# A change to a kernel

A Trainium2 kernel in Tile. Each change is traced through the code before it is run; then its result is given, and at the end why.

## The inputs

From the reference program:

~~~python
D_MODEL = 1024
BATCH = 1
SEQ = 512
DEPTH = 1
N_META = 16
EPS = 1e-6
ATT_HEADS = 8
ATT_HEAD_DIM = 64
ATT_WIDTH = ATT_HEADS * ATT_HEAD_DIM
Q_BLOCK = 128
HGRN_HEADS = 8
HGRN_K = 128
HGRN_V = 128
HGRN_KEY_WIDTH = HGRN_HEADS * HGRN_K
HGRN_WIDTH = HGRN_HEADS * HGRN_V
HGRN_CHUNK = 64
N_GROUPS = 4
EXPERTS_PER_GROUP = 8
N_EXPERTS = N_GROUPS * EXPERTS_PER_GROUP
TOP_K = 2
EXPERT_FF = 512
MOE_BLOCK = 128
IN_SIZES = (ATT_WIDTH, ATT_WIDTH, ATT_WIDTH, ATT_HEADS, HGRN_KEY_WIDTH, HGRN_KEY_WIDTH, HGRN_WIDTH, HGRN_WIDTH, D_MODEL, D_MODEL)
IN_WIDTH = sum(IN_SIZES)
kernel_name = 'hybrid_fox_hgrn2_hier_moe_block'
_drawn_inputs = setup_inputs
def setup_inputs(seed: int = 0) -> dict:
    key = jax.random.key(seed)
    ks = jax.random.split(key, 18)
    n = jax.random.normal
    f32 = jnp.float32
    return {
        'x': n(ks[0], (BATCH, SEQ, D_MODEL), f32),
        'meta_tokens': n(ks[1], (N_META, D_MODEL), f32),
        'norm_mix_w': 1.0 + 0.02 * n(ks[2], (DEPTH, D_MODEL), f32),
        'w_in': n(ks[3], (DEPTH, D_MODEL, IN_WIDTH), f32) * D_MODEL ** -0.5,
        'attn_forget_b': 3.0 + 0.5 * n(ks[4], (DEPTH, ATT_HEADS), f32),
        'hgrn_lb_logits': 0.1 * n(ks[5], (DEPTH + 1, HGRN_KEY_WIDTH), f32),
        'hgrn_norm_w': 1.0 + 0.02 * n(ks[6], (DEPTH, HGRN_V), f32),
        'w_attn_out': n(ks[7], (DEPTH, ATT_WIDTH, D_MODEL), f32) * ATT_WIDTH ** -0.5,
        'w_hgrn_out': n(ks[8], (DEPTH, HGRN_WIDTH, D_MODEL), f32) * HGRN_WIDTH ** -0.5,
        'w_o': n(ks[9], (DEPTH, D_MODEL, D_MODEL), f32) * D_MODEL ** -0.5,
        'norm_ffn_w': 1.0 + 0.02 * n(ks[10], (DEPTH, D_MODEL), f32),
        'w_router_group': n(ks[11], (DEPTH, D_MODEL, N_GROUPS), f32) * D_MODEL ** -0.5,
        'b_router_group': 0.01 * n(ks[12], (DEPTH, N_GROUPS), f32),
        'w_router_expert': n(ks[13], (DEPTH, D_MODEL, N_EXPERTS), f32) * D_MODEL ** -0.5,
        'b_router_expert': 0.01 * n(ks[14], (DEPTH, N_EXPERTS), f32),
        'w_expert_in': n(ks[15], (DEPTH, N_EXPERTS, D_MODEL, 2 * EXPERT_FF), f32) * D_MODEL ** -0.5,
        'w_expert_out': n(ks[16], (DEPTH, N_EXPERTS, EXPERT_FF, D_MODEL), f32) * EXPERT_FF ** -0.5,
        'norm_final_w': 1.0 + 0.02 * n(ks[17], (D_MODEL,), f32),
    }
def setup_inputs(seed=0):
    import zlib
    import numpy as np
    out = dict(_drawn_inputs(seed))
    spreads = {}
    factors = {'norm_mix_w': 2.969,
     'hgrn_norm_w': 16.431,
     'b_router_group': 26.597,
     'b_router_expert': 27.175,
     'norm_final_w': 8.239,
     'norm_ffn_w': 5.762}
    for name, (base, spread) in spreads.items():
        noise = np.random.default_rng([zlib.crc32(name.encode()), seed]).standard_normal(out[name].shape)
        drawn = base * np.exp(spread * noise) if base else spread * noise
        out[name] = jnp.asarray(drawn.astype(out[name].dtype))
    for name, factor in factors.items():
        out[name] = (out[name] * factor).astype(out[name].dtype)
    return out
~~~

## The kernel

This version passes the check below. Parts that the changes do not touch are left out, as marked.

~~~python
from contextlib import ExitStack
from itertools import chain
import numpy as np
import concourse.bass as bass
import concourse.tile as tile
from concourse import mybir
F32 = mybir.dt.float32
F32R = mybir.dt.float32r
BF16 = mybir.dt.bfloat16
I32 = mybir.dt.int32
U32 = mybir.dt.uint32
AF = mybir.ActivationFunctionType
ALU = mybir.AluOpType
AX = mybir.AxisListType
PSUM = bass.MemoryType.PSUM
M = 16
S = 512
L = M + S
D = 1024
KD = D // 128
NB = S // 128
EPS = 1e-6
NEG = -1.0e30
FAR = float(np.exp(25.0))
SLOT = 4 * L
SLOTS = 16
STREAM = 5
PIECES = 10
KEEP = 4
NP = 16
RING = 15
AHEAD = 2
class Stage:
    def __init__(self):
        self.side = []
    def add(self, gen):
        self.side.append(gen)
    def step(self, n=1):
        for _ in range(n):
            if not self.side:
                return
            try:
                next(self.side[0])
            except StopIteration:
                self.side.pop(0)
    def drain(self):
        while self.side:
            self.step()
def hybrid_block(tc, I, out, dbg=None):
    nc = tc.nc
    V, A, G, T = nc.vector, nc.scalar, nc.gpsimd, nc.tensor
    ctx = ExitStack()
    with ctx:
        sb = ctx.enter_context(tc.tile_pool(name="sb", bufs=1))
        ps = ctx.enter_context(tc.tile_pool(name="ps", bufs=1, space=PSUM))
        ctx.enter_context(tc.manual_schedule(engines={mybir.EngineType.SP}))
        def st(shape, dt=F32, tag=None, bufs=1, name=None):
            return sb.tile(shape, dt, tag=tag or name, bufs=bufs, name=name or tag)
        def slot(name, n=4, dt=F32, w=None, stream=False):
            t_ = sb.tile([128, SLOT], dt, tag="stream" if stream else "slot", bufs=STREAM if stream else SLOTS, name=name)
            w = w or {4: L, 2: 1024, 1: 2048}[n]
            return t_[:, :n * w].rearrange("p (n w) -> p n w", n=n)
        def piece(name, dt=F32, w=L, keep=False):
            return sb.tile([128, L], dt, tag="keep" if keep else "piece", bufs=KEEP if keep else PIECES, name=name)[:, :w]
        def bank(name, main=False):
            return ps.tile([128, 512], F32, tag="main" if main else "side", bufs=4, name=name)
        ident = st([128, 128], name="ident")
        io = piece("io", F32, 128)
        G.iota(io, pattern=[[1, 128]], base=0, channel_multiplier=-1, allow_small_or_imprecise_dtypes=True)
        V.tensor_scalar(ident, io, 0.0, None, op0=ALU.is_equal)
        mhalf = st([128, 8], name="mhalf")
        V.memset(mhalf, -0.5)
        ca, cc = slot("ca", 1)[:, 0], slot("cc", 1)[:, 0]
        used = {}
        def inside(c, n, dt=F32):
            o = used.get(id(c), 0)
            used[id(c)] = o + n
            return c[:, o:o + n].bitcast(dt)
        stage = Stage()
        state = {"n": 0}
        loads, tiles, made = [], [], {}
        def want(src, cols, parts):
            for o in parts:
                tiles.append((len(loads), o, min(parts[1] if len(parts) > 1 else cols, cols - o)))
            loads.append((src, cols))
        want(I["w_fa"], 1024, [0])
        for h in range(8):
            want(I["w_h"][2 * h], 2048, [0, 1024])
            want(I["w_h"][2 * h + 1], 2048, [0, 1024])
        for j in range(4):
            want(I["w_gh"][j], 2048, [0, 1024])
        for j in range(4):
            want(I["w_ho"][j], 2048, [0, 1024])
        for p in range(4):
            want(I["w_a"][p][:, :2048], 2048, [0, 1024])
            want(I["w_a"][p][:, 2048:], 1024, [0])
        for j in range(4):
            want(I["w_ga"][j], 2048, [0, 1024])
        for j in range(2):
            want(I["w_ao"][j], 2048, [0, 512, 1024, 1536])
        for n in range(2):
            for kk in range(2):
                want(I["w_o"][n, kk], 2048, [0, 1024])
        def fetch(i):
            if i < len(loads) and ("l", i) not in made:
                w = slot("w", 1, stream=True)[:, 0]
                nc.sync.dma_start(w[:, :loads[i][1]], loads[i][0])
                made["l", i] = w
        def cut(i):
            if i >= len(tiles) or ("s", i) in made:
                return
            li, o, c = tiles[i]
            fetch(li)
            w = made["l", li][:, o:o + c]
            ws = slot("ws", 2, F32R, stream=True)
            wh, wl = ws[:, 0, :c], ws[:, 1, :c]
            a = A.activation(wh, w, AF.Copy)
            b = V.tensor_tensor(wl, w, wh.bitcast(F32), op=ALU.subtract)
            if i < 2:
                tc.keep_in_program_order(a)
                tc.keep_in_program_order(b)
            made["s", i] = wh.rearrange("p (k c) -> p k c", c=128), wl.rearrange("p (k c) -> p k c", c=128)
        x2 = [slot(f"x{b}", 2) for b in range(2)]
        x = [x2[b // 2][:, b % 2] for b in range(NB)]
        xw = slot("xm", 2)
        xm = xw[:M, 0]
        nc.sync.dma_start(xm, I["meta"])
        nmw = xw[:, 1]
        nc.scalar.dma_start(nmw, I["norm_mix"].to_broadcast([128, D]))
        for b in range(NB):
            (nc.sync if b % 2 == 0 else nc.scalar).dma_start(x[b], I["x"][b * 128:(b + 1) * 128])
        fcol = st([128, 1], name="fcol")
        nc.sync.dma_start(fcol, I["fbias"])
        lbl = inside(cc, 16).rearrange("p (r h) -> p r h", r=2)
        nc.sync.dma_start(lbl, I["lbl"])
        hnw = st([128, 1], name="hnw")
        nc.sync.dma_start(hnw, I["hnw"])
        A.preload_act_table_set("natural_log_exp_and_others")
        uh = [slot(f"uh{i}", 4, F32R) for i in range(2)]
        ul = [slot(f"ul{i}", 4, F32R) for i in range(2)]
        def rms(src, n, scr):
            ss = st([128, 4], tag="ss", bufs=5, name="ss")
            for j in range(2):
                A.activation(scr[j], src[:, 512 * j:512 * j + 512], AF.Square, accum_out=ss[:n, j:j + 1])
            V.tensor_tensor(ss[:n, 2:3], ss[:n, 0:1], ss[:n, 1:2], op=ALU.add)
            V.tensor_scalar(ss[:n, 2:3], ss[:n, 2:3], 1.0 / D, EPS, op0=ALU.mult, op1=ALU.add)
            G.tensor_tensor(ss[:n, 3:4], ss[:n, 2:3], mhalf[:n, 0:1], op=ALU.pow)
            return ss[:n, 3:4]
        rows = {b: (M, xm, 0) if b < 0 else (128, x[b], M + 128 * b) for b in (0, 1, -1, 2, 3)}
        ys, rs_ = {}, {}
        for b, (n, src, c0) in rows.items():
            y = slot("y", 2)
            ys[b] = y[:, 0]
            G.tensor_tensor(ys[b][:n, 512:], src[:, 512:], nmw[:n, 512:], op=ALU.mult)
            rs_[b] = rms(src, n, [y[:n, 1, :512], y[:n, 1, 512:]])
        for b, (n, src, c0) in rows.items():
            y, r = ys[b], rs_[b]
            V.scalar_tensor_tensor(y[:n, :512], src[:, :512], r, nmw[:n, :512], op0=ALU.mult, op1=ALU.mult)
            A.activation(y[:n, 512:], y[:n, 512:], AF.Copy, scale=r)
            for i in range(2):
                pv = bank("pu").rearrange("p (k t) -> p k t", t=128)
                for k in range(4):
                    T.transpose(pv[:, k, :n], y[:n, 512 * i + 128 * k:512 * i + 128 * k + 128], ident[:n, :n])
                a, b_ = uh[i][:, :, c0:c0 + n], ul[i][:, :, c0:c0 + n]
                A.activation(a, pv[:, :, :n], AF.Copy)
                V.tensor_tensor(b_, pv[:, :, :n], a.bitcast(F32), op=ALU.subtract)
            if b == -1:
                cut(0)
        cut(0)
        cut(1)
        before = st([128, 128], BF16, name="before")
        V.tensor_scalar(before, io, 0.0, None, op0=ALU.is_gt)
        onesb = st([128, 128], BF16, name="onesb")
        V.memset(onesb, 1.0)
        ikey = st([128, 1], I32, name="ikey")
        for j in range(4):
            G.iota(ikey[32 * j:32 * j + 32], pattern=[[0, 1]], base=0, channel_multiplier=1)
        scr, scri = piece("scr"), piece("scri", I32)
        iq = scri[:, 0:32]
        G.iota(iq, pattern=[[1, 32]], base=0, channel_multiplier=0)
        key, keyi = scr[:, 320:328], scri[:, 192:200]
        qry = scr[:, 0:160].rearrange("p (j t) -> p j t", j=5)
        qryi = scri[:, 32:192].rearrange("p (j t) -> p j t", j=5)
        for j, sh in enumerate((0, 2, 3, 4, 5)):
            V.tensor_scalar(keyi[:, j:j + 1], ikey, sh, None, op0=ALU.logical_shift_right)
            V.tensor_copy(key[:, j:j + 1], keyi[:, j:j + 1])
            V.tensor_scalar(qryi[:, j], iq, sh, None, op0=ALU.logical_shift_right)
            V.tensor_copy(qry[:, j], qryi[:, j])
        mk = scr[:, 160:320].rearrange("p (j t) -> p j t", j=5)
        V.tensor_scalar(mk[:, 0], qry[:, 0], key[:, 0:1], None, op0=ALU.is_ge)
        V.tensor_scalar(mk[:, 1], qry[:, 1], key[:, 1:2], None, op0=ALU.is_equal)
        V.tensor_tensor(mk[:, 0], mk[:, 0], mk[:, 1], op=ALU.mult)
        for j in (1, 2, 3):
            V.tensor_scalar(mk[:, j], qry[:, j], key[:, j:j + 1], None, op0=ALU.is_gt)
            V.tensor_scalar(mk[:, 4], qry[:, j + 1], key[:, j + 1:j + 2], None, op0=ALU.is_equal)
            V.tensor_tensor(mk[:, j], mk[:, j], mk[:, 4], op=ALU.mult)
        m4c = inside(ca, 32 * NB, I32).rearrange("p (c t) -> p c t", c=NB)
        V.tensor_copy(m4c, mk[:, 0:1].to_broadcast([128, NB, 32]))
        mx_ = {}
        for j, w in ((1, 4), (2, 8), (3, 16)):
            mx_[w] = inside(ca, 16 * NB, I32).rearrange("p (c t) -> p c t", c=NB)
            V.tensor_copy(mx_[w].rearrange("p c (a t) -> p c a t", t=w),
                          mk[:, j].rearrange("p (a t) -> p a t", t=2 * w)[:, None, :, w:].to_broadcast([128, NB, 16 // w, w]))
        sel = inside(cc, 512, BF16).rearrange("p (h t) -> p h t", h=8)
        V.tensor_scalar(sel, qry[:, 0, 0:8, None].to_broadcast([128, 8, 128]), key[:, 0:1], -1.0,
                        op0=ALU.is_equal, op1=ALU.mult)
        identb = inside(cc, 64, BF16)
        V.tensor_copy(identb, ident)
        causal = inside(cc, 64, BF16)
        V.tensor_scalar(causal, io, 0.0, NEG, op0=ALU.is_gt, op1=ALU.mult)
        reset = inside(cc, L)
        V.memset(reset, 1.0)
        V.memset(reset[:, M:].rearrange("p (c t) -> p c t", c=NB)[:, :, 0:1], 0.0)
        zero1 = st([128, 1], name="zero1")
        V.memset(zero1, 0.0)
        def weights():
            i = state["n"]
            state["n"] += 1
            fetch(tiles[i][0])
            cut(i)
            if i + 1 < len(tiles):
                for j in range(AHEAD + 1):
                    fetch(tiles[i + 1][0] + j)
                cut(i + 1)
            return made.pop(("s", i))
        def mm3(p, wh, wl, mh, ml, nk, apart=False):
            for ii in ([[i] for i in range(len(p))] if apart else [range(len(p))]):
                for k in range(nk):
                    for j, (a, m) in enumerate(((wh, mh), (wh, ml), (wl, mh))):
                        for i in ii:
                            T.matmul(p[i], a[:, k], m(k, i), start=(k == 0 and j == 0), stop=(k == nk - 1 and j == 2))
                    stage.step()
        def proj(full):
            wh, wl = weights()
            if full:
                p = [bank("pj", True), bank("pk", True)]
                mm3([a[:, 0:264] for a in p], wh, wl, lambda k, i: uh[k // 4][:, k % 4, 264 * i:264 * i + 264],
                    lambda k, i: ul[k // 4][:, k % 4, 264 * i:264 * i + 264], KD, state["n"] <= 3)
                return [a[:, 0:264] for a in p]
            p = bank("pj", True)
            mm3([p], wh, wl, lambda k, i: uh[k // 4][:, k % 4, M:], lambda k, i: ul[k // 4][:, k % 4, M:], KD)
            return p
        def logistic(dst, src, floor=False):
            o = 0
            for p in src:
                A.activation(dst[:, o:o + p.shape[-1]], p, AF.Exp, scale=-1.0)
                o += p.shape[-1]
            V.tensor_scalar(dst, dst, FAR if floor else 2.0**63, None, op0=ALU.min)
            A.activation(dst, dst, AF.Ln, bias=1.0)
            A.activation(dst, dst, AF.Exp, scale=-1.0)
        def both(f, dst, src):
            for i in range(2):
                f(dst[:, 264 * i:264 * i + 264], src[i])
        pf = proj(True)
        fz = slot("fz")
        z, az, cf, t2 = (fz[:96, j] for j in range(4))
        both(lambda o, i_: V.tensor_scalar(o, i_[:96], fcol[:96], None, op0=ALU.add), z, pf)
        V.scalar_tensor_tensor(az, z, -1.0, z, op0=ALU.mult, op1=ALU.min)
        A.activation(az, az, AF.Exp)
        A.activation(az, az, AF.Ln, bias=1.0)
        V.scalar_tensor_tensor(z, z, 0.0, az, op0=ALU.min, op1=ALU.subtract)
        V.tensor_tensor_scan(cf, zero1[:96].to_broadcast([96, L]), z, 0.0, op0=ALU.add, op1=ALU.add)
        cb = inside(cc, L // 2, BF16)
        V.memset(cb, 0.0)
        V.tensor_copy(cb[0:96], cf)
        V.tensor_tensor(t2, cf, cb[0:96], op=ALU.subtract)
        V.tensor_copy(cb[32:64], t2[32:64])
        V.tensor_copy(cb[64:96], t2[64:96])
        V.tensor_tensor(t2[64:96], t2[64:96], cb[64:96], op=ALU.subtract)
        V.tensor_copy(cb[64:96], t2[64:96])
        if dbg:
            nc.sync.dma_start(dbg["c"], cf[0:8])
        lb = inside(cc, 32).rearrange("p (r h) -> p r h", r=4)
        V.tensor_tensor(lb[:, 2], lbl[:, 0], lbl[:, 1], op=ALU.max)
        for r in range(2):
            V.tensor_tensor(lb[:, r], lbl[:, r], lb[:, 2], op=ALU.subtract)
            A.activation(lb[:, r], lb[:, r], AF.Exp)
        V.tensor_tensor(lb[:, 2], lb[:, 0], lb[:, 1], op=ALU.add)
        V.reciprocal(lb[:, 3], lb[:, 2])
        V.tensor_tensor(lb[:, 0], lb[:, 0], lb[:, 3], op=ALU.mult)
        V.tensor_scalar(lb[:, 1], lb[:, 0], -1.0, 1.0, op0=ALU.mult, op1=ALU.add)
        ohT_h = [slot(f"ohh{i}", 4, F32R, S) for i in range(2)]
        ohT_l = [slot(f"ohl{i}", 4, F32R, S) for i in range(2)]
        sT = [inside(ca, S).rearrange("p (c t) -> p c t", c=NB) for i in range(2)]
        sD = [inside(ca, S // 4).rearrange("p (c t) -> p c t", c=NB) for i in range(2)]
        kt = inside(ca, 384).rearrange("p (c t) -> p c t", t=128)
        for i in range(2):
            V.memset(sT[i], 0.0)
            V.memset(sD[i], 0.0)
        mt_ = inside(cc, 256)[:M]
        LEV = (64, 32, 16, 8, 4)
        def hgrn(h, f, b, q, v, g, kd, qe):
            br = b[:, M:]
            def by(ap, w):
                return ap.rearrange("p (c t) -> p c t", t=w)
            ea, eb = slot("ea", 4, F32, S), slot("eb", 4, F32, S)
            fs = slot("fs", 4, F32, S)
            lev = [ea[:, 0], ea[:, 1], ea[:, 2], ea[:, 3], fs[:, 0]]
            qdg, kdg = eb[:, 0], eb[:, 2]
            vt, ss = (by(fs[:, j], 128) for j in (2, 3))
            pv = bank("pv")
            for c in range(NB):
                T.transpose(pv[:, 128 * c:128 * c + 128], v[:, M + 128 * c:M + 128 * c + 128], ident)
            A.activation(vt.rearrange("p c t -> p (c t)"), pv, AF.Copy)
            V.tensor_tensor(by(eb[:, 1], 128), by(br, 128)[:, :, 127:128].to_broadcast([128, 4, 128]), by(br, 128),
                            op=ALU.subtract)
            A.activation(eb[:, 1], eb[:, 1], AF.Exp)
            em = st([128, M], tag="em", bufs=2, name="em")
            A.activation(em, b[:, 0:M], AF.Exp, scale=-1.0, bias=b[:, M - 1:M])
            yield
            def levels(js):
                for j in js:
                    w = LEV[j]
                    n = S // (2 * w)
                    e, bb = by(lev[j], 2 * w), by(br, 2 * w)
                    an = bb[:, :, w - 1:w].to_broadcast([128, n, w])
                    V.tensor_tensor(e[:, :, :w], an, bb[:, :, :w], op=ALU.subtract)
                    V.tensor_tensor(e[:, :, w:], bb[:, :, w:], an, op=ALU.subtract)
# ... lines 319 to 413 left out
            V.tensor_scalar(rs[:, 1], rs[:, 0], 1.0 / 128, EPS, op0=ALU.mult, op1=ALU.add)
            G.tensor_tensor(rs[:, 2], rs[:, 1], mhalf[:, 0:4], op=ALU.pow)
            V.tensor_tensor(on.rearrange("p (c t) -> p c t", t=128), po.rearrange("p (c t) -> p c t", t=128),
                            rs[:, 2, :, None].to_broadcast([128, 4, 128]), op=ALU.mult)
            for _ in range(6):
                yield
# ... lines 420 to 423 left out
            V.scalar_tensor_tensor(oo, pt, hnw, g, op0=ALU.mult, op1=ALU.mult)
            A.activation(ohT_h[h // 4][:, h % 4], oo, AF.Copy)
            V.tensor_tensor(ohT_l[h // 4][:, h % 4], oo, ohT_h[h // 4][:, h % 4].bitcast(F32), op=ALU.subtract)
            yield
        for h in range(8):
            pf = proj(True)
            f, v, b, kd = (piece(n_, keep=n_ in "fv") for n_ in ("f", "v", "b", "kd"))
            q, g, qe = (piece(n_, F32, S) for n_ in ("q", "g", "qe"))
            logistic(f, pf, True)
            pi = proj(True)
            both(lambda o, i_: A.activation(o, i_, AF.Copy), v, pi)
            V.tensor_scalar(f, f, lb[:, 1, h:h + 1], lb[:, 0, h:h + 1], op0=ALU.mult, op1=ALU.add)
            A.activation(b, f, AF.Ln)
            V.tensor_tensor_scan(b, reset, b, 0.0, op0=ALU.mult, op1=ALU.add)
            V.tensor_scalar(f, f, -1.0, 1.0, op0=ALU.mult, op1=ALU.add)
            pq = proj(False)
            A.activation(q, pq, AF.Copy, scale=128 ** -0.5)
            pg = proj(False)
            logistic(g, [pg])
            stage.add(hgrn(h, f, b, q, v, g, kd, qe))
        mix = [slot(f"mix{i}", 4, F32, S) for i in range(2)]
        for d in range(KD):
            pg = proj(False)
            logistic(mix[d // 4][:, d % 4], [pg])
        stage.drain()
        if dbg:
            for i in range(2):
                nc.sync.dma_start(dbg["ohn"][i], ohT_h[i].bitcast(F32))
        for d in range(KD):
            wh, wl = weights()
            p = bank("py", True)
            mm3([p], wh, wl, lambda k, i: ohT_h[k // 4][:, k % 4], lambda k, i: ohT_l[k // 4][:, k % 4], KD)
            V.tensor_tensor(mix[d // 4][:, d % 4], p, mix[d // 4][:, d % 4], op=ALU.mult)
        oaT_h, oaT_l = slot("oah", 4, F32R, S), slot("oal", 4, F32R, S)
        def attend(pr, q, k, v):
            pa = slot("pa")
            pe, vt = pa[:, 0:3], pa[:, 3, :S].rearrange("p (c t) -> p c t", t=128)
            pv = bank("pv")
            for c in range(NB):
                T.transpose(pv[:, 128 * c:128 * c + 128], v[:, M + 128 * c:M + 128 * c + 128], ident)
            A.activation(vt.rearrange("p c t -> p (c t)"), pv, AF.Copy)
            yield
            pm = bank("pm")
            T.transpose(pm[:M, 0:128], v[:, 0:M], ident)
            vm = mt_[:, 128 * (pr % 2):128 * (pr % 2) + 128]
            V.tensor_copy(vm, pm[:M, :128])
            yield
            hd = [slice(64 * h, 64 * h + 64) for h in range(2)]
            pt_ = [slot("pt", 1)[:, 0] for _ in range(2)]
            pts = [p[:, 0:1664] for p in pt_]
            META = (1664, 1792, 1920, 896)
            def turned(i, ps_):
                pm = bank("ptm")
                for h in range(2):
                    pt = bank("ptr")
                    for c in range(i + 1):
                        T.transpose(pt[:, 128 * c:128 * c + 128], ps_[h][:, M + 128 * c:M + 128 * c + 128], ident)
                    T.transpose(pm[:M, 128 * h:128 * h + 128], ps_[h][:, 0:M], ident)
                    dst = bass.AP(pts[h].tensor, pts[h].offset + 128 * i, [list(pts[h].ap[0]), [384, i + 1], [1, 128]])
                    V.tensor_copy(dst, pt[:, :128 * (i + 1)].rearrange("p (c t) -> p c t", t=128))
                    V.tensor_copy(pt_[h][:M, META[i]:META[i] + 128], pm[:M, 128 * h:128 * h + 128])
                    yield
            tr = iter(())
            for i in range(NB):
                P = M + 128 * i
                qt = [q[hd[h], 128 * i:128 * i + 128] for h in range(2)]
                sp = [bank("s") for _ in range(2)]
                if i < 3:
                    parts = [[(sp[h], 0, P + 128)] for h in range(2)]
                else:
                    parts = [[(sp[h], 0, P), (bank("s2"), P, 128)] for h in range(2)]
                for j in range(len(parts[0])):
                    for h in range(2):
                        p_, k0, n = parts[h][j]
                        T.matmul(p_[:, :n], qt[h], k[hd[h], k0:k0 + n], start=True, stop=False)
                    for h in range(2):
                        p_, k0, n = parts[h][j]
                        T.matmul(p_[:, :n], sel[:, 2 * pr + h], cb[:, k0:k0 + n], start=False, stop=(k0 + n <= P))
                        if k0 + n > P:
                            T.matmul(p_[:, n - 128:n], identb, causal, start=False, stop=True)
                yield
                ps_ = [pe[:, (2 * i + h) % 3] for h in range(2)]
                for h in range(2):
                    mx = st([128, 8], tag="mx", bufs=4, name="mx")
                    for jj, (p_, k0, n) in enumerate(parts[h]):
                        V.tensor_reduce(mx[:, jj:jj + 1], p_[:, :n], axis=AX.X, op=ALU.max, negate=True)
                    if i == 3:
                        V.tensor_tensor(mx[:, 0:1], mx[:, 0:1], mx[:, 1:2], op=ALU.min)
                    for jj, (p_, k0, n) in enumerate(parts[h]):
                        A.activation(ps_[h][:, k0:k0 + n], p_[:, :n], AF.Exp, bias=mx[:, 0:1],
                                     accum_out=mx[:, 2 + jj:3 + jj])
                    if i == 3:
# ... lines 516 to 525 left out
            for c in range(NB):
                for h in range(2):
                    T.matmul(po[hd[h], 128 * c:], vt[:, c, hd[h]], pt_[h][:, 512 * c:384 * c + 512],
                             start=(c == 0), stop=(c == NB - 1))
                if c == 0:
                    for (o, c0, n) in ((META[0], 0, 384), (META[3], 384, 128)):
                        for h in range(2):
                            T.matmul(po[hd[h], c0:c0 + n], vm[:, hd[h]], pt_[h][:M, o:o + n], start=False, stop=False)
                yield
            A.activation(oaT_h[:, pr], po, AF.Copy)
            V.tensor_tensor(oaT_l[:, pr], po, oaT_h[:, pr].bitcast(F32), op=ALU.subtract)
            yield
        for pr in range(4):
            pk = proj(True)
            k_, v_, q_ = piece("k"), piece("v"), piece("q", F32, S)
            both(lambda o, i_: A.activation(o, i_, AF.Copy), k_, pk)
            pq = proj(False)
            A.activation(q_, pq, AF.Copy, scale=0.125)
            pv_ = proj(True)
            both(lambda o, i_: A.activation(o, i_, AF.Copy), v_, pv_)
            stage.add(attend(pr, q_, k_, v_))
        ga = [piece(f"ga{d}", F32, S, d < KEEP) for d in range(KD)]
        for d in range(KD):
            pg = proj(False)
            logistic(ga[d], [pg])
        stage.drain()
        if dbg:
            nc.sync.dma_start(dbg["oa"], oaT_h.bitcast(F32))
        mhl = [slot(f"mhl{b}", 2, F32R) for b in range(NB)]
        mixh, mixl = ([m[:, j].rearrange("p (d t) -> p d t", d=KD) for m in mhl] for j in range(2))
        for d in range(KD):
            wh, wl = weights()
            p = bank("py", True)
            mm3([p], wh, wl, lambda k, i: oaT_h[:, k], lambda k, i: oaT_l[:, k], 4)
            g, t = ga[d], mix[d // 4][:, d % 4]
            V.tensor_tensor(g, p, g, op=ALU.mult)
            V.tensor_tensor(t, t, g, op=ALU.add)
            for b in range(NB):
                tt = t[:, 128 * b:128 * b + 128]
                A.activation(mixh[b][:, d], tt, AF.Copy)
                V.tensor_tensor(mixl[b][:, d], tt, mixh[b][:, d].bitcast(F32), op=ALU.subtract)
        if dbg:
            for b in range(NB):
                nc.sync.dma_start(dbg["mixed"][b], mixh[b].bitcast(F32))
        nffn = [piece(f"nffn{n}", F32, S, True) for n in range(2)]
        for n in range(2):
            nc.sync.dma_start(nffn[n], I["norm_ffn"][:, 512 * n:512 * n + 512].to_broadcast([128, 512]))
        wbr = piece("wbr", keep=True)
        wr, br = wbr[:, :36 * KD].rearrange("p (k c) -> p k c", c=36), wbr[:, 36 * KD:36 * KD + 36]
        nc.sync.dma_start(wr, I["w_rt"])
        nc.sync.dma_start(br, I["b_rt"].to_broadcast([128, 36]))
        iota32 = st([128, 32], name="iota32")
        G.iota(iota32, pattern=[[1, 32]], base=0, channel_multiplier=0, allow_small_or_imprecise_dtypes=True)
        iota1 = st([128, 64], name="iota1")
        G.iota(iota1, pattern=[[1, 64]], base=1, channel_multiplier=0, allow_small_or_imprecise_dtypes=True)
        vh, vl = [], []
        rm = st([128, NB, 32], name="rm")
        ob = st([128, NB, 32], BF16, name="ob")
        gate = st([128, NB, 16], name="gate")
        extra = st([128, 2, 32], name="extra")
        extrai = st([128, 33], I32, name="extrai")
        yv, vT, sqs = {}, {}, {}
        def half(tb, n):
            c = slice(512 * n, 512 * n + 512)
            y, t = piece(f"y{n}", F32, S), piece(f"vT{n}", F32, S)
            if n == 0:
                sqs[tb] = st([128, 4], tag="sqs", bufs=4, name="sqs")
# ... lines 593 to 633 left out
        def rank(tb):
            pr = bank("prk")
            for j in range(tb):
                T.matmul(pr[:, :32], onesb, ob[:, j], start=(j == 0), stop=False)
            T.matmul(pr[:, :32], before, ob[:, tb], start=(tb == 0), stop=True)
            V.scalar_tensor_tensor(rm[:, tb], pr[:, :32], 1.0, ob[:, tb], op0=ALU.add, op1=ALU.mult)
# ... lines 640 to 662 left out
        def count():
            pc = bank("pcn")
            for j in range(NB):
                T.matmul(pc[:, :32], onesb, ob[:, j], start=(j == 0), stop=(j == NB - 1))
            V.tensor_scalar(extra[:, 0], pc[:, :32], 64.0, None, op0=ALU.is_gt)
            for j in range(1, NB):
                V.scalar_tensor_tensor(extra[:, 0], pc[:, :32], 64.0 + 128 * j, extra[:, 0], op0=ALU.is_gt, op1=ALU.add)
            V.tensor_reduce(extra[:, 1, 0:1], extra[:, 0], axis=AX.X, op=ALU.add)
            V.tensor_copy(extrai[:, 0:32], extra[:, 0])
            V.tensor_copy(extrai[:, 32:33], extra[:, 1, 0:1])
        chunks = {}
        def ahead(i):
            if i < 12 * NP and i not in chunks:
                w = slot("ch", 1, stream=i % RING >= RING - STREAM)[:, 0]
                for h in ([slice(0, 1024), slice(1024, 2048)] if i == 12 * NP - 1 else [slice(0, 2048)]):
                    nc.sync.dma_start(w[:, h], I["w_e"][i][:, h])
                chunks[i] = w
        def chunk(i):
            ahead(i)
            for j in range(i + 1, i + RING):
                ahead(j)
            return chunks.pop(i)
        J = {}
        def place(p, tb):
            if p not in J:
                J[p] = [piece("P", F32R, S, True).rearrange("p (b t) -> p b t", b=NB)]
            V.tensor_tensor(J[p][0][:, tb].rearrange("p (e s) -> p e s", e=2), iota1[:, None, :].to_broadcast([128, 2, 64]),
                            rm[:, tb].rearrange("p (e j) -> p e j", e=2)[:, :, p:p + 1].to_broadcast([128, 2, 64]),
                            op=ALU.is_equal)
        def places(p):
            J[p] = [piece("P", F32R, S, True).rearrange("p (b t) -> p b t", b=NB)]
            V.tensor_tensor(J[p][0].rearrange("p b (e s) -> p b e s", e=2),
                            iota1[:, None, None, :].to_broadcast([128, NB, 2, 64]),
                            rm.rearrange("p b (e j) -> p b e j", e=2)[:, :, :, p:p + 1].to_broadcast([128, NB, 2, 64]),
                            op=ALU.is_equal)
        def collect(p, tbs, main=False):
            if tbs[0] == 0:
                J[p].append([bank("pg", main) for _ in range(2)])
# ... lines 701 to 710 left out
        EARLY = 2
        for n in range(2):
            def part(p, tb, k, ab):
                cc = slice(512 * (k % 2), 512 * (k % 2) + 512)
                a, b_ = (z_.rearrange("p k c -> p (k c)")[:, cc] for z_ in ab)
                mh, ml = mixh[tb][:, k], mixl[tb][:, k]
                T.matmul(p, mh, a, start=(k == 0), stop=False)
                T.matmul(p, ml, a, start=False, stop=False)
                T.matmul(p, mh, b_, start=False, stop=(k == KD - 1))
            def add(p, tb):
                c = slice(512 * n, 512 * n + 512)
                V.tensor_tensor(x[tb][:, c], p, x[tb][:, c], op=ALU.add)
# ... lines 723 to 760 left out
        def turn(p):
# ... lines 762 to 771 left out
            PT = piece("PT", F32R, S, True)
# ... lines 773 to 789 left out
        def second(p):
# ... lines 791 to 800 left out
            py = [bank("pye", True) for _ in range(2)]
            def multiply(n, kk):
                w = chunk(12 * p + 8 + 2 * n + kk)
                for k in (2 * kk, 2 * kk + 1):
                    for e in range(2):
                        r = slice(64 * e, 64 * e + 64)
                        c = 1024 * (k % 2) + 512 * e
                        T.matmul(py[n][r], hs[2][:, 128 * k + 64 * e:128 * k + 64 * e + 64], w[:, c:c + 512],
                                 start=(k == 0), stop=(k == 3))
            def split(n):
                A.activation(yh[n], py[n], AF.Copy)
                V.tensor_tensor(yl[n], py[n], yh[n].bitcast(F32), op=ALU.subtract)
# ... lines 813 to 840 left out
        def scatter(p, n):
            PT, yh, yl = J[p]
            c = slice(512 * n, 512 * n + 512)
            for tb in range(NB):
                po = bank("pout")
                T.matmul(po, PT[:, tb], yh[n], start=True, stop=False)
                T.matmul(po, PT[:, tb], yl[n], start=False, stop=True)
                V.scalar_tensor_tensor(x[tb][:, c], po, gate[:, tb, p:p + 1], x[tb][:, c], op0=ALU.mult, op1=ALU.add)
                yield
        fin = {}
        def squares(tb, n):
            c = slice(512 * n, 512 * n + 512)
            if n == 0:
                fin[tb] = st([128, 4], tag="sqs", bufs=4, name="sqs"), [piece(f"o{j}", F32, S) for j in range(2)]
            ss, o = fin[tb]
            if n:
                G.tensor_tensor(o[1], x[tb][:, c], nfin[1], op=ALU.mult)
            A.activation(o[0], x[tb][:, c], AF.Square, accum_out=ss[:, n:n + 1])
        def scale(tb):
            ss = fin[tb][0]
            V.tensor_tensor(ss[:, 2:3], ss[:, 0:1], ss[:, 1:2], op=ALU.add)
            V.tensor_scalar(ss[:, 2:3], ss[:, 2:3], 1.0 / D, EPS, op0=ALU.mult, op1=ALU.add)
            G.tensor_tensor(ss[:, 3:4], ss[:, 2:3], mhalf[:, 0:1], op=ALU.pow)
        def finish(tb):
            ss, o = fin[tb]
            A.activation(o[1], o[1], AF.Copy, scale=ss[:, 3:4])
            V.scalar_tensor_tensor(o[0], x[tb][:, :512], ss[:, 3:4], nfin[0], op0=ALU.mult, op1=ALU.mult)
            for j in range(2):
                nc.sync.dma_start(out[128 * tb:128 * tb + 128, 512 * j:512 * j + 512], o[j])
# ... lines 870 to 887 left out
        with tc.If(nc.values_load(extrai[0:1, 32:33], min_val=0, max_val=16) > 0):
# ... lines 889 to 892 left out
            for half in range(2):
                with tc.For_i(0, 16) as p:
# ... lines 895 to 898 left out
                    with tc.For_i(0, nb):
                        P_ = piece("Px", F32R, S, True).rearrange("p (b t) -> p b t", b=NB)
# ... lines 901 to 903 left out
                        PT = piece("PTx", F32R, S, True).rearrange("p (b t) -> p b t", b=NB)
# ... lines 905 to 936 left out
                        for n in range(2):
                            for k in range(4):
                                w = slot("wx", 2)[:, 0, :512]
                                c = 1024 * (k % 2) + 512 * half
                                nc.sync.dma_start(w, I["w_e"][bass.ds(12 * p + 8 + 2 * n + k // 2, 1), :, c:c + 512]
                                                  .rearrange("o p c -> (o p) c"))
                                T.matmul(py[n], hs[2][:, 128 * k:128 * k + 128], w, start=(k == 0), stop=(k == 3))
                        yh, yl = piece("yhx", F32R, S), piece("ylx", F32R, S)
                        for n in range(2):
                            A.activation(yh, py[n], AF.Copy)
                            V.tensor_tensor(yl, py[n], yh.bitcast(F32), op=ALU.subtract)
                            c = slice(512 * n, 512 * n + 512)
                            for tb in range(NB):
                                po = bank("pox")
                                T.matmul(po, PT[:, tb], yh, start=True, stop=False)
                                T.matmul(po, PT[:, tb], yl, start=False, stop=True)
                                V.scalar_tensor_tensor(x[tb][:, c], po, gcol[:, tb:tb + 1], x[tb][:, c],
                                                       op0=ALU.mult, op1=ALU.add)
            nfin = [piece(f"nfin{n}", F32, S, True) for n in range(2)]
            for n in range(2):
                nc.sync.dma_start(nfin[n], I["norm_fin"][:, 512 * n:512 * n + 512].to_broadcast([128, 512]))
            for tb in range(NB):
                for n in range(2):
                    squares(tb, n)
                scale(tb)
                finish(tb)
def lay_out(i):
    f = np.ascontiguousarray
    w = i["w_in"][0]
    o = np.cumsum([0, 512, 512, 512, 8, 1024, 1024, 1024, 1024, 1024, 1024])
    def tiles(m):
        k, c = m.shape
        return m.reshape(k // 128, 128, c // 128, 128).transpose(2, 1, 0, 3).reshape(c // 128, 128, k)
    qa, ka, va, fa, qh, fh, ih, gh, ga, gt = (w[:, o[j]:o[j + 1]] for j in range(10))
    a = {"x": i["x"][0], "meta": i["meta_tokens"], "norm_mix": i["norm_mix_w"]}
    wf = np.zeros((1024, 128), w.dtype)
    fb = np.zeros((128, 1), w.dtype)
    for j in range(3):
        wf[:, 32 * j:32 * j + 8] = fa
        fb[32 * j:32 * j + 8, 0] = i["attn_forget_b"][0]
    a["w_fa"], a["fbias"] = tiles(wf)[0], fb
    a["lbl"] = i["hgrn_lb_logits"].reshape(2, 8, 128).transpose(2, 0, 1)
    a["hnw"] = i["hgrn_norm_w"].reshape(128, 1)
    tf, ti, tq, tg = tiles(fh), tiles(ih), tiles(qh), tiles(gh)
    a["w_h"] = np.stack([np.concatenate([tf, ti], 2), np.concatenate([tq, tg], 2)], 1).reshape(16, 128, 2048)
    def pairs(m, n=2):
        t = tiles(m)
        return t.reshape(8 // n, n, 128, -1).transpose(0, 2, 1, 3).reshape(8 // n, 128, -1)
    a["w_gh"], a["w_ho"], a["w_ga"] = pairs(gt), pairs(i["w_hgrn_out"][0]), pairs(ga)
    a["w_a"] = np.concatenate([tiles(ka), tiles(qa), tiles(va)], 2)
    a["w_ao"] = pairs(i["w_attn_out"][0], 4)
    a["w_o"] = i["w_o"][0].reshape(2, 4, 128, 2, 512).transpose(3, 0, 2, 1, 4).reshape(2, 2, 128, 2048)
    a["norm_ffn"], a["norm_fin"] = i["norm_ffn_w"], i["norm_final_w"].reshape(1, 1024)
    a["w_rt"] = np.concatenate([i["w_router_group"][0], i["w_router_expert"][0]], 1).reshape(8, 128, 36).transpose(1, 0, 2)
    a["b_rt"] = np.concatenate([i["b_router_group"], i["b_router_expert"]], 1)
    wi = i["w_expert_in"][0].reshape(2, 16, 8, 128, 1024).transpose(1, 2, 3, 0, 4)
    wo = i["w_expert_out"][0].reshape(2, 16, 2, 2, 128, 2, 512).transpose(1, 5, 2, 4, 3, 0, 6)
    a["w_e"] = np.concatenate([wi.reshape(16, 8, 128, 2048), wo.reshape(16, 4, 128, 2048)], 1).reshape(192, 128, 2048)
    return {k: f(v) for k, v in a.items()}
def kernel(**inputs):
    import concourse.bacc as bacc
    from concourse.bass_utils import run_bass_kernel_spmd
    nc = bacc.Bacc("TRN2", target_bir_lowering=False, num_devices=1)
    arrays = lay_out({k: np.asarray(v) for k, v in inputs.items()})
    ins = {k: nc.dram_tensor(k, a.shape, mybir.dt.from_np(a.dtype), kind="ExternalInput").ap() for k, a in arrays.items()}
    out = nc.dram_tensor("out", (1, S, D), F32, kind="ExternalOutput").ap()
    with tile.TileContext(nc) as tc:
        hybrid_block(tc, ins, out.rearrange("b s d -> (b s) d"))
    r = run_bass_kernel_spmd(nc, [arrays], core_ids=[0])
    return r.results[0]["out"]
~~~

## The check

Each version is built for the chip and then run in the instruction-level simulator with its race detector on. The run must end, and the outputs must be finite and agree with the reference within bounds. A version can fail by a data race, a semaphore race, a deadlock, NaN or inf, wrong values, a read of memory that it has not written, or a refusal by the build. The simulator fills memory that was never written with NaN and refuses most reads of bytes that still belong to an earlier tile. Tile gives a tile its slot at its first write; tiles of one tag take their slots in the order in which the code first writes them, while other ready work may be reordered; a deadlock over slots is found when the kernel is built.

## Change 1, to the kernel above

~~~diff
--- before.py
+++ after.py
@@ -151,12 +151,11 @@
         for b, (n, src, c0) in rows.items():
             y = slot("y", 2)
             ys[b] = y[:, 0]
-            G.tensor_tensor(ys[b][:n, 512:], src[:, 512:], nmw[:n, 512:], op=ALU.mult)
             rs_[b] = rms(src, n, [y[:n, 1, :512], y[:n, 1, 512:]])
         for b, (n, src, c0) in rows.items():
             y, r = ys[b], rs_[b]
-            V.scalar_tensor_tensor(y[:n, :512], src[:, :512], r, nmw[:n, :512], op0=ALU.mult, op1=ALU.mult)
-            A.activation(y[:n, 512:], y[:n, 512:], AF.Copy, scale=r)
+            for c in (slice(0, 512), slice(512, 1024)):
+                V.scalar_tensor_tensor(y[:n, c], src[:, c], r, nmw[:n, c], op0=ALU.mult, op1=ALU.mult)
             for i in range(2):
                 pv = bank("pu").rearrange("p (k t) -> p k t", t=128)
                 for k in range(4):
@@ -201,9 +200,6 @@
             mx_[w] = inside(ca, 16 * NB, I32).rearrange("p (c t) -> p c t", c=NB)
             V.tensor_copy(mx_[w].rearrange("p c (a t) -> p c a t", t=w),
                           mk[:, j].rearrange("p (a t) -> p a t", t=2 * w)[:, None, :, w:].to_broadcast([128, NB, 16 // w, w]))
-        sel = inside(cc, 512, BF16).rearrange("p (h t) -> p h t", h=8)
-        V.tensor_scalar(sel, qry[:, 0, 0:8, None].to_broadcast([128, 8, 128]), key[:, 0:1], -1.0,
-                        op0=ALU.is_equal, op1=ALU.mult)
         identb = inside(cc, 64, BF16)
         V.tensor_copy(identb, ident)
         causal = inside(cc, 64, BF16)
@@ -254,20 +250,15 @@
         pf = proj(True)
         fz = slot("fz")
         z, az, cf, t2 = (fz[:96, j] for j in range(4))
-        both(lambda o, i_: V.tensor_scalar(o, i_[:96], fcol[:96], None, op0=ALU.add), z, pf)
+        both(lambda o, i_: V.tensor_scalar(o, i_[:8], fcol[:8], None, op0=ALU.add), z, pf)
         V.scalar_tensor_tensor(az, z, -1.0, z, op0=ALU.mult, op1=ALU.min)
         A.activation(az, az, AF.Exp)
         A.activation(az, az, AF.Ln, bias=1.0)
         V.scalar_tensor_tensor(z, z, 0.0, az, op0=ALU.min, op1=ALU.subtract)
-        V.tensor_tensor_scan(cf, zero1[:96].to_broadcast([96, L]), z, 0.0, op0=ALU.add, op1=ALU.add)
-        cb = inside(cc, L // 2, BF16)
-        V.memset(cb, 0.0)
-        V.tensor_copy(cb[0:96], cf)
-        V.tensor_tensor(t2, cf, cb[0:96], op=ALU.subtract)
-        V.tensor_copy(cb[32:64], t2[32:64])
-        V.tensor_copy(cb[64:96], t2[64:96])
-        V.tensor_tensor(t2[64:96], t2[64:96], cb[64:96], op=ALU.subtract)
-        V.tensor_copy(cb[64:96], t2[64:96])
+        V.tensor_tensor_scan(cf, zero1[:8].to_broadcast([8, L]), z, 0.0, op0=ALU.add, op1=ALU.add)
+        chl = inside(cc, 2 * L, F32R).rearrange("p (j t) -> p j t", j=2)[0:8]
+        V.tensor_copy(chl[:, 0], cf)
+        V.tensor_tensor(chl[:, 1], cf, chl[:, 0].bitcast(F32), op=ALU.subtract)
         if dbg:
             nc.sync.dma_start(dbg["c"], cf[0:8])
         lb = inside(cc, 32).rearrange("p (r h) -> p r h", r=4)
@@ -455,7 +446,7 @@
             mm3([p], wh, wl, lambda k, i: ohT_h[k // 4][:, k % 4], lambda k, i: ohT_l[k // 4][:, k % 4], KD)
             V.tensor_tensor(mix[d // 4][:, d % 4], p, mix[d // 4][:, d % 4], op=ALU.mult)
         oaT_h, oaT_l = slot("oah", 4, F32R, S), slot("oal", 4, F32R, S)
-        def attend(pr, q, k, v):
+        def attend(pr, X, Y, v):
             pa = slot("pa")
             pe, vt = pa[:, 0:3], pa[:, 3, :S].rearrange("p (c t) -> p c t", t=128)
             pv = bank("pv")
@@ -486,7 +477,7 @@
             tr = iter(())
             for i in range(NB):
                 P = M + 128 * i
-                qt = [q[hd[h], 128 * i:128 * i + 128] for h in range(2)]
+                r = slice(128 * i, 128 * i + 128)
                 sp = [bank("s") for _ in range(2)]
                 if i < 3:
                     parts = [[(sp[h], 0, P + 128)] for h in range(2)]
@@ -495,10 +486,9 @@
                 for j in range(len(parts[0])):
                     for h in range(2):
                         p_, k0, n = parts[h][j]
-                        T.matmul(p_[:, :n], qt[h], k[hd[h], k0:k0 + n], start=True, stop=False)
-                    for h in range(2):
-                        p_, k0, n = parts[h][j]
-                        T.matmul(p_[:, :n], sel[:, 2 * pr + h], cb[:, k0:k0 + n], start=False, stop=(k0 + n <= P))
+                        kk = slice(k0, k0 + n)
+                        T.matmul(p_[:, :n], X[h][0][:, r], Y[:, 2 * h, kk], start=True, stop=False)
+                        T.matmul(p_[:, :n], X[h][1][0:66, r], Y[0:66, 2 * h + 1, kk], start=False, stop=(k0 + n <= P))
                         if k0 + n > P:
                             T.matmul(p_[:, n - 128:n], identb, causal, start=False, stop=True)
                 yield
@@ -537,13 +527,27 @@
             yield
         for pr in range(4):
             pk = proj(True)
-            k_, v_, q_ = piece("k"), piece("v"), piece("q", F32, S)
-            both(lambda o, i_: A.activation(o, i_, AF.Copy), k_, pk)
+            Y = slot("Y", 4, F32R)
+            X = [[piece(f"X{h}{j}", F32R, S) for j in range(2)] for h in range(2)]
+            for h in range(2):
+                r = slice(64 * h, 64 * h + 64)
+                nc.scalar.dma_start(Y[64:66, 2 * h + 1], chl[2 * pr + h:2 * pr + h + 1])
+                V.memset(X[h][1][64:66], -1.0)
+                both(lambda o, i_: A.activation(o, i_[r], AF.Copy), Y[0:64, 2 * h], pk)
+                for i in range(2):
+                    o = slice(264 * i, 264 * i + 264)
+                    V.tensor_tensor(Y[0:64, 2 * h + 1, o], pk[i][r], Y[0:64, 2 * h, o].bitcast(F32), op=ALU.subtract)
+                G.tensor_copy(Y[64:128, 2 * h], Y[0:64, 2 * h].bitcast(F32))
             pq = proj(False)
-            A.activation(q_, pq, AF.Copy, scale=0.125)
+            for h in range(2):
+                r = slice(64 * h, 64 * h + 64)
+                A.activation(X[h][0][0:64], pq[r], AF.Copy, scale=0.125)
+                V.scalar_tensor_tensor(X[h][0][64:128], pq[r], 0.125, X[h][0][0:64].bitcast(F32), op0=ALU.mult, op1=ALU.subtract)
+                G.tensor_copy(X[h][1][0:64], X[h][0][0:64].bitcast(F32))
             pv_ = proj(True)
+            v_ = piece("v")
             both(lambda o, i_: A.activation(o, i_, AF.Copy), v_, pv_)
-            stage.add(attend(pr, q_, k_, v_))
+            stage.add(attend(pr, X, Y, v_))
         ga = [piece(f"ga{d}", F32, S, d < KEEP) for d in range(KD)]
         for d in range(KD):
             pg = proj(False)
~~~

### Trace

1. The diff, hunk by hunk.
- RMS prologue: the GpSimd product into `ys[b][:n, 512:]` and the ScalarE rescale go. VectorE now makes both halves of `y` through `scalar_tensor_tensor`.
- `sel` goes from `cc` (512 words).
- Forget gate: the inputs of `tensor_scalar` and the scan operand shrink from 96 partitions to 8. `cb` (264 words of `cc`) gives way to `chl` (1056 words, F32R, partitions 0 to 7).
- `attend` takes `X`, `Y` in place of `q`, `k`.
- `qt` becomes a column slice `r`.
- Score matmuls: two F32R products per head, 128 rows and 66 rows deep, then the causal BF16 product.
- Pair loop: `Y` takes a "slot" tile, the four `X` take "piece" tiles, a DMA on the ScalarE queue copies `chl` rows into `Y`, and ScalarE, VectorE and GpSimd fill the rest.

2. RMS prologue. Does every read of `y` have a writer? `y = ys[b]` is `y[:, 0]`, 1024 wide. The loop writes columns 0:512 and 512:1024 on `:n` partitions, and the transposes read `512 * i + 128 * k` up to 1024. The scratch is `y[:n, 1, :512]` and `y[:n, 1, 512:]`, apart from it. The first write of each `y` is now the Square activation in `rms`, still in the order of `rows`. Operands `src`, `r`, `nmw` all start at partition 0. Nothing is lost here.

3. Space in `cc`. The tile gives `slot("cc", 1)[:, 0]`, which is 2048 words. In code order: `lbl` 16, `identb` 64, `causal` 64, `reset` 528, `chl` 1056, `lb` 32, `mt_` 256, which sum to 2016. The limit of 2048 holds with 32 words left. `sel` and `cb` are read only in the matmul that the diff replaces, among the printed lines.

4. Forget gate, shapes. The unchanged line reads `z, az, cf, t2 = (fz[:96, j] for j in range(4))`, so `z` and `cf` still have 96 partitions. The changed call is `V.tensor_scalar(o, i_[:8], fcol[:8], None, op0=ALU.add)`, with `o` coming from `both` as `dst[:, 264 * i:264 * i + 264]`. For i = 0 the output is [96, 264] and the input is [8, 264], with a scalar of [8, 1]; for i = 1 the same. Does anything cut `z` to 8? `both` slices only columns. So the output and input differ in partition count, 96 against 8, with no broadcast asked for. The Trainium skill's SBUF page says that one instruction carries a single count of active channels, so an instruction with both counts cannot be encoded as written. A builder that compares operand shapes refuses it.

5. The same mismatch further down. The scan writes `cf` [96, 528] from `zero1[:8].to_broadcast([8, L])` and `z` [96, 528]: two inputs of one instruction disagree. Then `V.tensor_copy(chl[:, 0], cf)` has an output of [8, 528] and an input of [96, 528]. The subtraction `V.tensor_tensor(chl[:, 1], cf, chl[:, 0].bitcast(F32), ...)` mixes 96 with 8 and 8. Four call sites show it, and none of them lies in an omitted region.

6. If shapes were not compared, would data be wrong? With the output's count of 96 in the first call, `pf` rows 0:96 and `fcol` rows 0:96 exist in memory, and rows 0:8 would come out right; with 8, rows 8:96 of `z` would be unwritten and read by the `az` operation. The outcome would depend on which operand sets the count. That is a builder question; the mismatch itself is plain in the lines.

7. The `chl` copy: `nc.scalar.dma_start(Y[64:66, 2 * h + 1], chl[2 * pr + h:2 * pr + h + 1])`. For pr = 0, h = 0 the destination is [2, 528], F32R, partitions 64 and 65. The source is [1, 2, 528], F32R, partition 0. Element counts agree at 1056; the dimension lists do not. What of the dtype? `Y` is `slot("Y", 4, F32R)` and `chl` is `inside(cc, 2 * L, F32R)`, so they look equal. The Trainium skill's DMA page, however, states that a float32r source is read as float32, so a float32r destination always casts, and that a casting DMA is legal only from GpSimd, enforced at build time. This DMA is issued on the ScalarE queue, which is HWDGE. No bitcast to F32 stands on either side. That is a second, independent refusal, met for all eight pair-and-head combinations.

8. Score algebra. Product one: `X[h][0]` holds the rounded query on rows 0:64 and its remainder on 64:128, against `Y[:, 2 * h]`, the rounded key in both halves. Product two: rows 0:64 are the rounded query against the key remainder, and rows 64:66 are -1.0 against the high and low parts of the cumulative gate. The sum is the score less the key's gate, which is what `sel` with -1.0 and `cb` gave. The first matmul has `start=True`; the stop falls on product two, or on the causal one when `k0 + n > P`. For i = 0, P = 16 and n = 144: the causal product covers columns 16 to 143 and closes the group. For i = 3 part 0, n = 400 = P, and product two stops. The arithmetic holds.

9. First writers of `X` and `Y`. `X[h][1]` has rows 64:66 by memset and 0:64 by the GpSimd copy; only 0:66 are read. `Y[:, 2 * h + 1]` has rows 0:64 by VectorE in two 264 column halves and 64:66 by DMA; only 0:66 are read. `X[h][0]` and `Y[:, 2 * h]` are written on all 128 rows. GpSimd touches no PSUM: its sources are SBUF views. No unwritten read shows.

10. Slots. Long-lived "slot" tiles in the pair loop: `cc`, two `x`, two `uh`, two `ul`, two `mix`, `oaT_h`, `oaT_l`, which is 11. Pair 0 adds `Y`, `pa` and two `pt`: 15 of 16. `Y` of pair 1 is therefore a 16th if the `pt` tiles come first, and takes the last free slot. If `Y` of pair 1 were first written before the second `pt` of pair 0, that `pt` would take the last free slot. The deciding order for later pairs runs through `turned` and partly omitted lines of `attend`, so a slot deadlock stays possible, not shown. Pieces: 5 per pair, 10 for two pairs, against `PIECES = 10`; pair 2 waits for pair 0's release, which does not depend on pair 2 by the printed reads.

11. Weighing. Steps 4 and 5 (96 against 8 partitions in one instruction) and step 7 (an F32R DMA that casts on an HWDGE queue) are both met while the instructions are being built, on every schedule and before any slot question of step 10 is reached. The forget-gate call comes first in code order. The expected outcome is that the build refuses the kernel; the slot deadlock ranks behind it as a possibility.

Verdict before the run: the build refuses it (chance of passing: 4 in 100).

### Result

The version was refused by the build.

~~~text
AssertionError: tensor_scalar partition size mismatch: AP[0] has 96 partitions, AP[1] has 8 partitions
  line 1008, in kernel: hybrid_block(tc, ins, out.rearrange("b s d -> (b s) d"))
  line 253, in hybrid_block: both(lambda o, i_: V.tensor_scalar(o, i_[:8], fcol[:8], None, op0=ALU.add), z, pf)
  line 249, in both: f(dst[:, 264 * i:264 * i + 264], src[i])
  line 253, in <lambda>: both(lambda o, i_: V.tensor_scalar(o, i_[:8], fcol[:8], None, op0=ALU.add), z, pf)
~~~

## Trying a fix

Steps 4 and 5 found this fault: in `tensor_scalar`, AP[0] is the 96-partition output from `fz[:96, j]` and AP[1] is the 8-partition `i_[:8]`. The repair must give `z`, `az` and `cf` 8 partitions. Step 7's casting DMA of `chl` into `Y`, with its unequal dimension lists, is mended too.

~~~diff
--- before.py
+++ after.py
@@ -250,5 +250,5 @@
         pf = proj(True)
         fz = slot("fz")
-        z, az, cf, t2 = (fz[:96, j] for j in range(4))
+        z, az, cf = (fz[:8, j] for j in range(3))
         both(lambda o, i_: V.tensor_scalar(o, i_[:8], fcol[:8], None, op0=ALU.add), z, pf)
         V.scalar_tensor_tensor(az, z, -1.0, z, op0=ALU.mult, op1=ALU.min)
@@ -532,5 +532,6 @@
             for h in range(2):
                 r = slice(64 * h, 64 * h + 64)
-                nc.scalar.dma_start(Y[64:66, 2 * h + 1], chl[2 * pr + h:2 * pr + h + 1])
+                for j in range(2):
+                    nc.gpsimd.dma_start(Y[64 + j:65 + j, 2 * h + 1], chl[2 * pr + h:2 * pr + h + 1, j])
                 V.memset(X[h][1][64:66], -1.0)
                 both(lambda o, i_: A.activation(o, i_[r], AF.Copy), Y[0:64, 2 * h], pk)
~~~

The gate chain then has 8 partitions in every operand, and each `Y` row gets a [1, 528] copy from a queue that may cast; the values are already rounded, so the cast keeps them. Space in `cc` stays at 2016 of 2048 words. The main risk is step 10: `Y` of a later pair may take its slot before the second `pt` of the pair being attended. That rests on left-out yields, so passing is likely but not certain. Chance of passing: 64 in 100.

The patched version was refused by the build.

~~~text
AssertionError: memset: ap has dtype dt.float32r, which MEMSET cannot write (the compiler back end fails NEFF generation with NCC_IXCG864, an ISA check); memset a float32 bitcast of the access pattern instead, ap.bitcast(dt.float32), which fills it with the constant's float32 bits (a float32r matmul truncates the low 12 mantissa bits of whatever the tile holds)
  line 1009, in kernel: hybrid_block(tc, ins, out.rearrange("b s d -> (b s) d"))
  line 536, in hybrid_block: V.memset(X[h][1][64:66], -1.0)
~~~

### A second try, on top of the first

The first fault is gone: the build now gets past the gate chain, and past the copies of `chl` into `Y`, and stops on a second fault that it hid. `X[h][1]` is `piece(f"X{h}{j}", F32R, S)` for j = 1, so `X[h][1][64:66]` is a float32r view, and the added line `V.memset(X[h][1][64:66], -1.0)` asks MEMSET to write float32r, which the message says it cannot. The change set this off by placing the constant multiplier of the gate rows in rows 64 and 65 of a float32r tile. The repair can put the same -1.0 there as float32. The element size is unchanged, and -1.0 has only zero mantissa bits, so truncation of the low 12 in the matmul loses nothing. No other printed memset writes a float32r view.

~~~diff
--- before.py
+++ after.py
@@ -534,5 +534,5 @@
                 for j in range(2):
                     nc.gpsimd.dma_start(Y[64 + j:65 + j, 2 * h + 1], chl[2 * pr + h:2 * pr + h + 1, j])
-                V.memset(X[h][1][64:66], -1.0)
+                V.memset(X[h][1][64:66].bitcast(F32), -1.0)
                 both(lambda o, i_: A.activation(o, i_[r], AF.Copy), Y[0:64, 2 * h], pk)
                 for i in range(2):
~~~

The memset now writes float32 into the same 4-byte words, and the matmul still reads the float32r view, so its 66 rows stay written with the right constant. The patch takes no new space and adds no instruction. What remains is behind it: the instructions of the pair loop not yet built, and the order of the first writes of `Y` and of the two `pt` tiles against 16 slots, which rests on left-out lines. Passing is moderately likely. Chance of passing: 66 in 100.

The patched version passed the check.

The run confirms the float32 view for the memset: the build accepts it and the outputs agree. When the second message came, only the two `chl` copies of pair 0 and head 0 had been built, not all the copies of `chl` into `Y`. The patch cures the fault for the check, with the same constant in the same rows, and gives up nothing of the change. The need for the split of the `chl` copy by row is not proven. The slot risk in both forecasts was a guess at left-out lines; no deadlock appeared. The patched version was not run on a chip.

## Why change 1 failed

The builder requires equal partition counts of the output and the tensor input of `tensor_scalar`, as the first message shows. Before the change this call read `i_[:96]` and wrote the 96 partitions of `z`, so the two agreed. The second fault has its own rule, from the second message: MEMSET cannot write float32r, though a float32 view of the same words may be filled. The code before the change passed the build, so it had no memset on a float32r view.

On a chip. The build refuses this version, so no program exists and nothing reaches a chip.

The trace in hindsight. Step 4 decided it, and step 5's four call sites recount correctly. The result settles step 6's doubt: the builder compares the counts and refuses. One sentence of step 3 is wrong as written: `cb` is read not only in the score matmul but also by the two old subtractions into `t2`, among them `V.tensor_tensor(t2, cf, cb[0:96], op=ALU.subtract)`. The diff removes those lines too, so nothing follows from it. Step 3's sum of 2016 holds.

Step 9 looked at who writes rows 64:66 of `X[h][1]`, but not at whether a memset may write that dtype; the second refusal lay there. Step 7's refusal of the ScalarE copy is not run, because the build stopped earlier and the first try had already moved the copy. Step 10 rested on left-out lines of `attend`; in the patched version, which keeps the change's slots and pieces, no slot deadlock appeared.

To carry over. When a change narrows the partition range of an instruction's inputs, check the range of the output view as well, including views defined on a line that the diff leaves untouched and passed through a helper that slices only columns. For each new write, check also that the instruction can write the dtype of its view.
